# A change to a kernel

A Trainium2 kernel in Tile for eight cores. Each change is traced through the code before it is run; then its result is given, and at the end why.

## The inputs

From the reference program:

~~~python
D_MODEL = 1024
BATCH = 1
SEQ = 256
DEPTH = 2
GRID_W = 64
CTX_LEN = 256
LN_EPS = 1e-5
HEAD_DIM = 64
N_HEADS_A = D_MODEL // (2 * HEAD_DIM)
V_DIM = 2 * HEAD_DIM
QK_W = N_HEADS_A * 2 * HEAD_DIM
V_W = N_HEADS_A * V_DIM
ATTN_OUT = V_W
ATTN_SCALE = HEAD_DIM ** -0.5
Q_BLOCK = 128
ROPE_BASE = 10000.0
ROPE_AXIS_PAIRS = HEAD_DIM // 4
CHUNK = 128
SGU_GROUPS = 4
SGU_W = D_MODEL // 2
SGU_GC = SGU_W // SGU_GROUPS
AB_IN = 2 * QK_W + V_W + 2 * SGU_W
AB_OUT = ATTN_OUT + SGU_W
AB_SPLITS = [QK_W, 2 * QK_W, 2 * QK_W + V_W, 2 * QK_W + V_W + SGU_W]
POOL_WINDOWS = (2, 4, 8, 16)
N_POOL_GROUPS = len(POOL_WINDOWS)
POOL_W = D_MODEL
POOL_GC = POOL_W // N_POOL_GROUPS
P_HEADS = 8
N_KEYS = 128
N_EXPERTS = N_KEYS * N_KEYS
P_TOPK = 16
D_KEY = 256
D_KEY_HALF = D_KEY // 2
PEER_BLOCK = 128
kernel_name = 'hybrid_diffattn_sgu_pool_peer_trunk'
~~~

The reference program's inputs, by name, type and shape, before any split over the cores:

~~~text
x: bfloat16 [1, 256, 1024]
c: bfloat16 [1, 1024]
ctx: bfloat16 [1, 256, 1024]
c_ctx: bfloat16 [1024]
ada_w: bfloat16 [2, 1024, 6144]
ada_b: bfloat16 [2, 6144]
ln_g: bfloat16 [2, 2, 1024]
ln_b: bfloat16 [2, 2, 1024]
ab_w_in: bfloat16 [1, 1024, 4096]
ab_w_out: bfloat16 [1, 1536, 1024]
diff_lam: bfloat16 [1, 4, 64]
diff_norm_g: bfloat16 [1, 128]
sgu_ln_g: bfloat16 [1, 512]
sgu_ln_b: bfloat16 [1, 512]
sgu_w: bfloat16 [1, 4, 128, 128]
sgu_b: bfloat16 [1, 4, 128]
pool_w_in: bfloat16 [1, 1024, 1024]
pool_w_grp: bfloat16 [1, 4, 256, 256]
pool_scale: bfloat16 [1, 1024]
pool_w_out: bfloat16 [1, 1024, 1024]
peer_wq: bfloat16 [2, 1024, 2048]
peer_keys: bfloat16 [2, 8, 2, 128, 128]
peer_u: bfloat16 [2, 16384, 1024]
peer_v: bfloat16 [2, 16384, 1024]
~~~

## The kernel

This version passes the check below. Parts that the changes do not touch are left out, as marked.

~~~python
import contextlib
import math
import numpy as np
import ml_dtypes
import concourse.bass as bass
from concourse import mybir
import concourse.kernels.custom_comms.mesh as mesh
BF = mybir.dt.bfloat16
F32 = mybir.dt.float32
U16 = mybir.dt.uint16
ACT = mybir.ActivationFunctionType
ALU = mybir.AluOpType
AX = mybir.AxisListType
RG = [list(range(8))]
ALPHA = 4.0 ** 0.25
EPS = 1e-5
LAM_INIT = 0.8 - 0.6 * math.exp(0.0)
# ... lines 18 to 24 stand in the diff
    return {
        "sgu_w": (None, s4, None, None),
        "sgu_b": (None, s4, None),
        "sgu_ln_g": (None, s8),
        "sgu_ln_b": (None, s8),
        "pool_w_in": (None, None, s4),
        "pool_w_grp": (None, s4, None, "hbm"),
        "pool_scale": (None, s8),
        "pool_w_out": (None, s8, None),
# ... lines 34 to 38 left out
def _consts():
# ... lines 40 to 45 left out
    cosT = np.cos(ang).T[idx].astype(np.float32)
    sinT = np.sin(ang).T[idx].astype(np.float32)
# ... lines 48 to 54 left out
    for g, w in enumerate((2, 4, 8, 16)):
# ... lines 56 to 68 left out
def kernel(tc, ins, outs):
    nc = tc.nc
    dr = {k: nc.inline_tensor(np.ascontiguousarray(v), name="c_" + k) for k, v in _consts().items()}
    out = outs[0]
    pid = nc.sync.partition_id()
    V, T, S, G = nc.vector, nc.tensor, nc.scalar, nc.gpsimd
    with contextlib.ExitStack() as st:
# ... lines 76 to 85 left out
        def sb(shape, dt, name, tag=None):
            return P.tile(shape, dt, name=nm(name), tag=tag or name)
        def wk(shape, dt, tag):
            return W2.tile(shape, dt, name=nm(tag), tag=tag)
        def pu(shape, dt=F32):
            return PU.tile(shape, dt, name=nm("pu"), tag="U")
        def pv(shape, dt=F32):
            return PV.tile(shape, dt, name=nm("pv"), tag="V")
        def pt(shape, dt=BF):
            return PT.tile(shape, dt, name=nm("pt"), tag="T")
        def evac(o, i, k):
            if k % 2 == 0:
                V.tensor_copy(o, i)
            else:
                S.copy(o, i)
        hist = []
        SYNC = mybir.DependencyInfo(mybir.DependencyClass.Sync, mybir.DependencyReason.DATA)
        def ld(o, i, after=None, depth=0):
            d = nc.sync.dma_start(o, i).ins
            if after is not None:
                tc.add_manual_dep(d, after.name, SYNC, reason="paced load")
            n = 2
            for x in o.shape:
                n *= x
            if depth:
# ... lines 111 to 117 stand in the diff
            return d
        def bc(ap, n, ax):
            sh = list(ap.shape)
            sh.insert(ax, n)
            return ap.unsqueeze(ax).to_broadcast(sh)
        S.preload_act_table_set(GELU)
        craw = sb([128, 2, 8], BF, "craw")
        ld(craw[:, 0, :], ins["c"][0].rearrange("(p k) -> p k", p=128))
        ld(craw[:, 1, :], ins["c_ctx"][:].rearrange("(p k) -> p k", p=128))
        R2 = sb([128, 16384], BF, "early", "R2")
        R4 = sb([128, 16384], BF, "early2", "R4")
        adv = ins["ada_w"][:].rearrange("l (p k) n -> l p k n", p=128)
        A0a = R2[:, 0:2048].rearrange("p (k n) -> p k n", k=8)
        ld(A0a, adv[0, :, :, bass.ds(pid * 256, 256)])
        cA = sb([128, 128], BF, "cA")
        ld(cA[:], dr["cA"][:])
        ident = cA[:, 0:128]
        brA = sb([12, 128], BF, "brA")
        ld(brA[0:2, :], ins["ada_b"][0, bass.ds(pid * 256, 256)].rearrange("(m p) -> m p", p=128))
        xs = R2[:, 10240:12288].rearrange("p (b d) -> p b d", b=2)
        ld(xs, ins["x"][0].rearrange("(b p) d -> p b d", p=128))
        cs = R2[:, 12288:14336].rearrange("p (b d) -> p b d", b=2)
        ld(cs, ins["ctx"][0].rearrange("(b p) d -> p b d", p=128))
        ld(brA[2:6, :], ins["ada_b"][0, bass.ds(pid * 512 + 2048, 512)].rearrange("(m p) -> m p", p=128))
        ld(brA[6:12, :], ins["ada_b"][1, bass.ds(pid * 768, 768)].rearrange("(m p) -> m p", p=128))
        def tcols(rows, n, name):
            p = pt([128, n])
            T.transpose(p[:], rows, ident[0:n, 0:n])
            c = sb([128, n], F32, name)
            V.tensor_copy(c[:], p[:])
            return c
        wz = sb([128, 512], BF, "wz")
        V.memset(wz[:], 0.0)
        epst = sb([128, 1], F32, "epst")
        V.memset(epst[:], EPS)
        def warm(n):
# ... lines 154 to 160 stand in the diff
        sil = sb([128, 8, 2], BF, "sil")
        V.tensor_scalar(sil[:].rearrange("p k s -> p s k"), th[:], 0.5, None, ALU.mult)
        bA0 = tcols(brA[0:2, :], 2, "bA0")
        def ada(Aw, n, bias, ns, name):
            pm = pv([128, n, ns])
            for m in range(n):
                for k in range(8):
                    T.matmul(pm[:, m, :], Aw[:, k, m * 128:(m + 1) * 128], sil[:, k, 0:ns], start=(k == 0), stop=(k == 7))
            src = sb([128, n, ns], F32, name + "s")
            e = V.tensor_tensor(src[:], pm[:], bc(bias, ns, 2), ALU.add).ins
            M = sb([128, 8, n * ns], F32, name)
            mesh.tile_mesh_allgather_device(tc, M[:], src[:].rearrange("p m s -> p (m s)"), "R p m -> S p R m", replica_groups=RG)
            return M[:].rearrange("p r (m s) -> p (r m) s", s=ns), e
        M0a, ev = ada(A0a, 2, bA0[:], 2, "M0a")
        wv = ins["ab_w_in"][0].rearrange("(k p) n -> p k n", p=128)
        wsg = R2[:, 2048:3072].rearrange("p (k n) -> p k n", k=8)
        ld(wsg[:, :, 0:64], wv[:, :, bass.ds(pid * 64 + 3072, 64)], after=ev)
        ld(wsg[:, :, 64:128], wv[:, :, bass.ds(pid * 64 + 3584, 64)])
        win = R2[:, 3072:6144].rearrange("p (k s n) -> p k s n", k=8, s=3)
        for s in range(2):
            ld(win[:, :, s, :], wv[:, :, bass.ds(pid * 128 + s * 1024, 128)], depth=3)
        cB = sb([128, 128, 16], BF, "cB", "GT")[:].rearrange("p a b -> p (a b)")[:, 0:1280].bitcast(U16)
        ld(cB, dr["cB"][:], depth=3)
# ... lines 184 to 187 left out
        ld(win[:, :, 2, :], wv[:, :, bass.ds(pid * 128 + 2048, 128)], depth=3)
        lamr = sb([128, 4, 64], BF, "lamr")
        ld(lamr[:], ins["diff_lam"][0].partition_broadcast(128), depth=3)
        A0b = R2[:, 6144:10240].rearrange("p (k n) -> p k n", k=8)
        for h in range(4):
            ld(A0b[:, h * 2:h * 2 + 2], adv[0, :, h * 2:h * 2 + 2, bass.ds(pid * 512 + 2048, 512)], depth=3)
        sgw = sb([128, 128], BF, "sgw")
        ld(sgw[:], ins["sgu_w"][0, 0], depth=3)
        sgl = sb([128, 2, 64], BF, "sgl")
        ld(sgl[:, 0, :], ins["sgu_ln_g"][0].partition_broadcast(128), depth=3)
        ld(sgl[:, 1, :], ins["sgu_ln_b"][0].partition_broadcast(128), depth=3)
        brB = sb([67, 128], BF, "brB")
        ld(brB[0:32, :], ins["ln_g"][:].rearrange("l s (k p) -> (l s k) p", p=128), depth=3)
        ld(brB[32:64, :], ins["ln_b"][:].rearrange("l s (k p) -> (l s k) p", p=128), depth=3)
        ld(brB[64:65, :], ins["diff_norm_g"][:], depth=3)
        ld(brB[65:66, :], ins["sgu_b"][0], depth=3)
        ld(brB[66:67, :], ins["pool_scale"][:], depth=3)
# ... lines 205 to 219 stand in the diff
            ld(keys[l][:], ins["peer_keys"][l, 0].rearrange("h k d -> k h d"), depth=3)
# ... lines 221 to 236 stand in the diff
        pwi = R4[:, 6144:8192].rearrange("p (k n) -> p k n", k=8)
        for h in range(2):
# ... lines 239 to 281 stand in the diff
        sqj = sb([128, 128], F32, "sqj")
        pA = pv([128, 2, 128])
# ... lines 284 to 289 stand in the diff
                T.matmul(pqk[:, s, :], win[:, k, s, :], hx[:, k, :], start=(k == 0), stop=(k == 7))
        for b in range(2):
            S.activation(gA[:, b, 64:128], pA[:, b, 64:128], ACT.Gelu_apprx_tanh, accum_out=sst[:, b, 0:1])
            S.activation(gA[:, b, 0:64], pA[:, b, 0:64], ACT.Gelu_apprx_tanh)
            S.activation(sqj[:, 0:64], gA[:, b, 64:128], ACT.Square, accum_out=sst[:, b, 1:2])
        sall = sb([128, 8, 4], F32, "sall")
        mesh.tile_mesh_allgather_device(tc, sall[:], sst[:].rearrange("p b s -> p (b s)"), "R p m -> S p R m", replica_groups=RG)
        S.preload_act_table_set(LN_EXP)
        qk = gd_[:, 512:1024].rearrange("p (s n) -> p s n", s=2)
        S.copy(qk, pqk[:])
        pkc = pv([128, 256])
        for k in range(8):
            T.matmul(pkc[:], win[:, k, 1, :], hc[:, k, :], start=(k == 0), stop=(k == 7))
        prot = pu([128, 512])
        T.matmul(prot[:], rot, qk.rearrange("p s t -> p (s t)"), start=True, stop=True)
        kT = gd_[:, 1024:1536]
        S.copy(kT[:, 0:256], pkc[:])
        t1 = R4[:, 14336:15360].bitcast(F32).rearrange("p (s n) -> p s n", s=2)
        V.tensor_tensor(t1, pqk[:], bc(cosT, 2, 1), ALU.mult)
        t2 = R4[:, 15360:16384].bitcast(F32).rearrange("p (s n) -> p s n", s=2)
        V.tensor_tensor(t2, prot[:].rearrange("p (s t) -> p s t", s=2), bc(sinT, 2, 1), ALU.mult)
        qT = sb([128, 256], BF, "qT")
        V.tensor_tensor(qT[:], t1[:, 0, :], t2[:, 0, :], ALU.add)
        V.tensor_tensor(kT[:, 256:512], t1[:, 1, :], t2[:, 1, :], ALU.add)
        pvv = pt([128, 4, 128], F32)
        for j in range(4):
            src = hc if j < 2 else hx
            for k in range(8):
                T.matmul(pvv[:, j, :], src[:, k, (j % 2) * 128:(j % 2) * 128 + 128], win[:, k, 2, :], start=(k == 0), stop=(k == 7))
        lp = sb([128, 2, 64], F32, "lp")
        G.tensor_tensor(lp[:], lamr[:, 0:4:2, :], lamr[:, 1:4:2, :], ALU.mult)
        iotaE = sb([128, 128, 16], BF, "iotaE")
# ... lines 322 to 327 stand in the diff
        rst = sb([128, 2], F32, "rst")
# ... lines 329 to 354 stand in the diff
        bB = tcols(brB[:], 67, "bB")
# ... lines 356 to 416 stand in the diff
        def rscatter(o, i, stream):
            mesh.tile_mesh_einops_device(tc, o, i, reduce="R p S f -> S p f", op=ALU.add, replica_groups=RG, stream=stream)
        def out_half(chunks, gate, b, hook):
            pfv = pf[:, b].rearrange("p s k t -> p k s t")
            pys = []
            for hh in range(2):
                py = pv([128, 4, 128])
                for d4 in range(4):
                    for ci, (l, r) in enumerate(chunks):
                        T.matmul(py[:, d4, :], l(hh * 4 + d4), r, start=(ci == 0), stop=(ci == len(chunks) - 1))
                    if (hh, d4) == (1, 1):
                        hook()
                pyv = py[:].rearrange("p k (s t) -> p k s t", s=8)
                if hh == 0:
                    for kk in range(4):
                        S.activation(pfv[:, kk], pyv[:, kk], ACT.Identity, scale=gate[:, kk:kk + 1])
                else:
                    V.tensor_tensor(pfv[:, 4:8], pyv, gate[:, 4:8].unsqueeze(2).unsqueeze(3).to_broadcast([128, 4, 8, 16]), ALU.mult)
            rscatter(rs[:, b].rearrange("p k t -> p (k t)"), pf[:, b].rearrange("p s k t -> p s (k t)"), b)
        def out_full(chunks, gate):
            pfs = pf[:].rearrange("p b s k t -> p (b s k t)").rearrange("p (s b k t) -> p s b k t", s=8, b=2, k=8)
            pfv = pfs.rearrange("p s b k t -> p k b s t")
            for d2 in range(4):
                py = pv([128, 2, 256])
                for dd in range(2):
                    for ci, (l, r) in enumerate(chunks):
                        T.matmul(py[:, dd, :], l(d2 * 2 + dd), r, start=(ci == 0), stop=(ci == len(chunks) - 1))
                pyv = py[:].rearrange("p k (b s t) -> p k b s t", b=2, s=8)
                for dd in range(2):
                    k = d2 * 2 + dd
                    if d2 % 2 == 0:
                        S.activation(pfv[:, k], pyv[:, dd], ACT.Identity, scale=gate[:, k:k + 1])
                    else:
                        V.tensor_scalar(pfv[:, k], pyv[:, dd], gate[:, k:k + 1], None, ALU.mult)
            rscatter(rs[:].rearrange("p b k t -> p (b k t)"), pfs.rearrange("p s b k t -> p s (b k t)"), 0)
        zz = sb([128, 2, 2, 8, 16], F32, "zz")
        zc = sb([128, 2, 8, 16], F32, "zc")
        zA = sb([128, 2, 8, 16], F32, "zA")
        xg = sb([128, 2, 8, 16], F32, "xg")
        ho = sb([128, 2, 8, 16], BF, "ho")
        msb = sb([128, 2, 16], F32, "msb")
        rsd = sb([128, 2, 16], F32, "rsd")
        def bcv(ap, n):
            return ap.unsqueeze(1).unsqueeze(3).to_broadcast([128, n, 8, 16])
        def norm_a(res, lo, hi):
            sl = slice(lo, hi)
            n = hi - lo
            V.scalar_tensor_tensor(zz[:, 0, sl], res[:, sl], ALPHA, rs[:, sl], ALU.mult, ALU.add)
            S.activation(zz[:, 1, sl], zz[:, 0, sl], ACT.Square)
            s2 = wk([128, 2, 2, 16], F32, "s2")
            for q in range(2):
                V.tensor_reduce(s2[:, q, 0:n], zz[:, q, sl].rearrange("p b k t -> p b t k"), AX.X, ALU.add)
            pm = pt([128, 2, 2, 16], F32)
            T.matmul(pm[:, :, 0:n], ones[:], s2[:, :, 0:n], start=True, stop=True)
            return pm
        def norm_b(pm, lo, hi, A, B, o):
            sl = slice(lo, hi)
            n = hi - lo
            ms = msb[:, sl]
            V.tensor_copy(ms, pm[:, 0, 0:n])
            m2 = wk([128, 2, 16], F32, "m2")
            V.tensor_tensor(m2[:, 0:n], ms, ms, ALU.mult)
            V.tensor_tensor(m2[:, 0:n], pm[:, 1, 0:n], m2[:, 0:n], ALU.subtract)
            S.activation(rsd[:, sl], m2[:, 0:n], ACT.Ln, bias=epst[:])
            S.activation(rsd[:, sl], rsd[:, sl], ACT.Exp, scale=-0.5)
            sh = [128, n, 8, 16]
            rb = rsd[:, sl].unsqueeze(2).to_broadcast(sh)
# ... lines 484 to 490 stand in the diff
            return H
        def residual(gi, name):
            x = sb([128, 2, 8, 16], F32, name)
            rb = rsd[:].unsqueeze(2).to_broadcast([128, 2, 8, 16])
            G.tensor_tensor(xg[:], zc[:], bcv(lng[:, gi * 8:gi * 8 + 8], 2), ALU.mult)
# ... lines 496 to 510 stand in the diff
            for h in range(2):
# ... lines 512 to 518 stand in the diff
        p = pt([128, 8, 2, 16])
        for k in range(8):
            T.transpose(p[:, k].rearrange("p b t -> p (b t)"), xo32[:, k * 128:(k + 1) * 128], ident[0:32, 0:32])
# ... lines 522 to 528 stand in the diff
            for h in range(2):
                for k in range(8):
                    T.matmul(pq[:, h, :].rearrange("p (r t) -> p r t", r=8), wq[l][:, k, h * 128:h * 128 + 128], H[:, :, k, :], start=(k == 0), stop=(k == 7))
            q = wk([128, 2, 128], BF, "q")
            S.copy(q[:], pq[:])
            s = pv([128, 2, 128])
            for h in range(2):
                T.matmul(s[:, h, :], q[:, h, :], keysT[l][:, h, :], start=True, stop=True)
            return s
        def topk(s):
            tv = wk([128, 2, 16], F32, "tv")
            ti = wk([128, 2, 16], U16, "ti")
            tmp = wk([128, 2, 128], F32, "tmp")
# ... lines 542 to 547 left out
            cand = wk([128, 70], F32, "cand")
            X = wk([128, 70], F32, "X")
            Xe = X[:].bitcast(BF).rearrange("p (n w) -> p n w", w=2)
            Xi = X[:].bitcast(U16).rearrange("p (n w) -> p n w", w=2)
            pi = wk([128, 16], U16, "pi")
            for h in range(2):
                V.max_index(ti[:, h, 0:8], tv[:, h, 0:8], s[:, h, :])
            for (a0, a1, nb, o) in RECT:
                na = a1 - a0
                sh = [128, na, nb]
                V.tensor_tensor(cand[:, o:o + na * nb].rearrange("p (a b) -> p a b", b=nb),
                                tv[:, 0, a0:a1].unsqueeze(2).to_broadcast(sh), tv[:, 1, 0:nb].unsqueeze(1).to_broadcast(sh), ALU.add)
            nb0 = wk([128, 1], F32, "nb0")
            V.tensor_scalar(nb0[:], cand[:, 0:1], -1.0, None, ALU.mult)
            S.activation(Xe[:, :, 0], cand[:], ACT.Exp, bias=nb0[:])
            for h in range(2):
                V.max_index(ti[:, h, 8:16], tv[:, h, 8:16], tmp[:, h, :])
            t8 = wk([128, 2, 8], F32, "t8")
            c2 = wk([128, 70], F32, "c2")
            V.max(t8[:, 0, :], cand[:])
            V.tensor_scalar(pi[:], ti[:, 0, :], 128.0, 128.0, ALU.mult, ALU.add)
            V.match_replace(c2[:], t8[:, 0, :], cand[:], NEG)
            for (a0, a1, nb, o) in RECT:
                na = a1 - a0
                sh = [128, na, nb]
                V.tensor_tensor(Xi[:, o:o + na * nb, 1].rearrange("p (a b) -> p a b", b=nb),
                                pi[:, a0:a1].unsqueeze(2).to_broadcast(sh), ti[:, 1, 0:nb].unsqueeze(1).to_broadcast(sh), ALU.add)
            V.max(t8[:, 1, :], c2[:])
            Y = wk([128, 70], F32, "Y")
            V.scalar_tensor_tensor(Y[:], cand[:], t8[:, 1, 7:8], X[:], ALU.is_ge, ALU.mult)
            y16 = wk([128, 16], F32, "y16")
            Y2 = wk([128, 70], F32, "Y2")
# ... lines 580 to 584 left out
            ab = wk([128, 2, 16], U16, "ab")
            V.tensor_scalar(ab[:, 0, :], yi, 7, None, ALU.logical_shift_right)
            V.tensor_scalar(ab[:, 1, :], yi, 127, None, ALU.bitwise_and)
            Zg = wk([128, 1], F32, "Zg")
            V.tensor_reduce(Zg[:], ye, AX.X, ALU.add)
            PK = wk([128, 3, 16], BF, "PK")
            V.tensor_scalar(PK[:, 0, :], ab[:, 0, :], -1.0, None, ALU.add)
            V.tensor_copy(PK[:, 1, :], ab[:, 1, :])
            V.reciprocal(Zg[:], Zg[:])
            V.tensor_scalar(PK[:, 2, :], ye, Zg[:, 0:1], None, ALU.mult)
            return PK
        def send_picks(PK, b):
            pk = pt([48, 128])
            T.transpose(pk[:], PK[:].rearrange("p x k -> p (x k)"), ident)
            ss = wk([48, 128], BF, "ss")
            S.copy(ss[:], pk[:])
            sd = wk([128, 3, 16], BF, "sd")
            mesh.tile_mesh_alltoall_device(tc, sd[:], ss[:], "R (x k) (S t) -> S (R k) x t", sizes={"k": 16}, replica_groups=RG, stream=b)
            return sd
        def onehots(sd):
            Bo = sb([128, 128, 16], BF, "Bo")
            Ao = sb([128, 128, 16], BF, "Ao")
            sh = [128, 128, 16]
            V.tensor_tensor(Bo[:], iotaE[:], sd[:, 1, :].unsqueeze(1).to_broadcast(sh), ALU.is_equal)
            V.tensor_tensor(Ao[:], iotaE[:], sd[:, 0, :].unsqueeze(1).to_broadcast(sh), ALU.is_equal)
            V.tensor_tensor(Ao[:], Ao[:], sd[:, 2, :].unsqueeze(1).to_broadcast(sh), ALU.mult)
            return Ao, Bo
        def gates(Ao, Bo, b):
            GT = sb([128, 128, 16], BF, "GT")
            for t4 in range(4):
                pG = pv([128, 4, 128])
                for tt in range(4):
                    T.matmul(pG[:, tt, :], Bo[:, :, t4 * 4 + tt], Ao[:, :, t4 * 4 + tt], start=True, stop=True)
                S.copy(GT[:, :, t4 * 4:t4 * 4 + 4].rearrange("p i t -> p t i"), pG[:])
            Gd = wk([128, 8, 256], BF, "Gd")
            mesh.tile_mesh_alltoall_device(tc, Gd[:], GT[:].rearrange("p (S i) t -> p S (i t)", S=8), replica_groups=RG, stream=b)
            return Gd
        def weigh(act, Gd, b):
            for i4 in range(4):
                a = act[:, b, i4 * 4:i4 * 4 + 4, :].rearrange("p i (r t) -> p i r t", r=8)
# ... lines 625 to 631 stand in the diff
                b, i4 = divmod(c, 4)
                p = pu([128, 4, 128])
                for ii in range(4):
                    for k in range(8):
                        T.matmul(p[:, ii, :].rearrange("p (r t) -> p r t", r=8), uT[l][:, i4 * 4 + ii, k, :], H[b][:, :, k, :], start=(k == 0), stop=(k == 7))
                pend.append((p, b, i4))
            def ugelu(n):
                for _ in range(n):
                    p, b, i4 = pend.pop(0)
# ... lines 641 to 674 stand in the diff
            out_half([((lambda d, i=i: vS[l][:, i, d * 128:d * 128 + 128]), act[:, 1, i, :]) for i in range(16)], gate, 1, hook)
# ... lines 676 to 697 stand in the diff
                for k4 in range(4):
# ... lines 699 to 705 stand in the diff
                ld(u1[:, i], uview[1, :, i], after=w0 if i == 0 else None, depth=3)
            queue_u(1, u1)
            load_q(1)
            vS[1] = sb([128, 16, 1024], BF, "vS1", "R4")
            for i in range(6):
                ld(vS[1][:, i], vview[1, :, i], depth=3)
# ... lines 712 to 721 stand in the diff
        pm = norm_a(res, 1, 2)
        norm_b(pm, 1, 2, f1[0], f1[1], ho)
        H = gather("x2H")
        res = residual(1, "x2")
        F(2)
        Hk = sb([128, 2, 16, 128], BF, "Hk", "act")[:, 0].rearrange("p k (r b t) -> p (k r b t)", r=8, b=2).rearrange("p (k r b t) -> p k r b t", k=8, r=8, b=2)
        for b in range(2):
            src = H[:, :, b].rearrange("p r k t -> p k r t")
            hk = V.tensor_copy(Hk[:, 0:4, :, b, :], src[:, 0:4]).ins
            S.copy(Hk[:, 4:8, :, b, :], src[:, 4:8])
        load_v1(6, 10, hk)
        pz = pv([128, 2, 128])
        Hn = Hk.rearrange("p k r b t -> p k (r b t)")
        for a in range(2):
            for k in range(8):
                T.matmul(pz[:, a, :], Hn[:, k, a * 128:a * 128 + 128], Wc[:, k, :], start=(k == 0), stop=(k == 7))
        z2 = sb([128, 2, 128], BF, "z2")
        V.tensor_copy(z2[:], pz[:])
        pm2 = pv([128, 256])
        for a in range(2):
            T.matmul(pm2[:], z2[:, a, :], pmb[:, a, :], start=(a == 0), stop=(a == 1))
        mT = sb([128, 256], BF, "mT")
# ... lines 744 to 754 stand in the diff
        norm_b(pm, 1, 2, lng[:, 24:32], lnb[:, 24:32], ob)
        po_ = pt([128, 2, 128])
        for b in range(2):
            T.transpose(po_[:, b], ob[:, b].rearrange("p k t -> p (k t)"), ident)
        oc = sb([128, 2, 128], BF, "oc", "z2")
        V.tensor_copy(oc[:], po_[:])
        OA = sb([128, 8, 2, 8, 16], BF, "OA", "H")[:].rearrange("p r b k t -> p r b (k t)")
        mesh.tile_mesh_allgather_device(tc, OA.rearrange("p r b f -> p r (b f)"), oc[:].rearrange("p b f -> p (b f)"), "R p f -> S p R f", replica_groups=RG)
        ov = out[0].rearrange("(R b t) (k p) -> k t R b p", b=2, t=16, p=128)
        for k in range(8):
            nc.sync.dma_start(out=ov[k], in_=OA[k * 16:k * 16 + 16])
~~~

## The check

Each version is built for the chip and then run in the instruction-level simulator with its race detector on. The run must end, and the outputs must be finite and agree with the reference within bounds. A version can fail by a data race, a semaphore race, a deadlock, NaN or inf, wrong values, a read of memory that it has not written, or a refusal by the build. The simulator fills memory that was never written with NaN and refuses most reads of bytes that still belong to an earlier tile. Tile gives a tile its slot at its first write; tiles of one tag take their slots in the order in which the code first writes them, while other ready work may be reordered; a deadlock over slots is found when the kernel is built.

## Change 1, to the kernel above

~~~diff
--- before.py
+++ after.py
@@ -18,7 +18,6 @@
 NEG = -3.0e38
 LN_EXP = "natural_log_exp_and_others"
 GELU = "gelu_apprx_tanh_and_others"
-PACE = 1 << 20
 def input_shard_spec():
     s8 = ("core_a", "core_b", "hbm")
     s4 = ("core_a", "core_b")
@@ -111,7 +110,7 @@
                 acc = n
                 for (pd, pn) in reversed(hist):
                     acc += pn
-                    if acc > PACE:
+                    if acc > (depth << 18):
                         tc.add_manual_dep(d, pd.name, SYNC, reason="paced load")
                         break
             hist.append((d, n))
@@ -154,7 +153,7 @@
             p = pt([128, 512], F32)
             for _ in range(n):
                 T.matmul(p[:], wz[:, 0:128], wz[:], start=True, stop=True)
-        warm(9)
+        warm(12)
         th = sb([128, 2, 8], F32, "th")
         S.activation(th[:], craw[:], ACT.Tanh, scale=0.5)
         V.scalar_tensor_tensor(th[:], th[:], 1.0, craw[:], ALU.add, ALU.mult)
@@ -205,15 +204,10 @@
         uview = ins["peer_u"][:].rearrange("l (i p) d -> l p i d", p=128)
         vview = ins["peer_v"][:].rearrange("l (i p) d -> l p i d", p=128)
         R3 = sb([128, 16, 1024], BF, "R3")
-        for i in range(0, 4):
-            ld(R3[:, i], uview[0, :, i], depth=3)
         wo_ = sb([128, 128, 16], BF, "wo_", "Bo")[:].rearrange("p a b -> p (a b)")
         woa = wo_[:, 0:1024]
-        ld(woa, ins["ab_w_out"][0, bass.ds(pid * 128, 128), :], depth=3)
         wob = wo_[0:64, 1024:2048]
-        ld(wob, ins["ab_w_out"][0, bass.ds(pid * 64 + 1024, 64), :], depth=3)
         xo32 = sb([128, 128, 16], BF, "xo32", "Ao")[0:32].rearrange("p a b -> p (a b)")[:, 0:1024]
-        ld(xo32, ins["x"][0, bass.ds(pid * 32, 32), :], depth=3)
         keys, wq = [None, None], [None, None]
         def load_q(l):
             keys[l] = sb([128, 2, 128], BF, "keys%d" % l)
@@ -221,16 +215,14 @@
             wq[l] = sb([128, 8, 256], BF, "wq%d" % l, "wq")
             for h in range(2):
                 ld(wq[l][:, h * 4:h * 4 + 4], ins["peer_wq"][l].rearrange("(k p) n -> p k n", p=128)[:, h * 4:h * 4 + 4], depth=3)
-        for i in range(4, 10):
+        ld(woa, ins["ab_w_out"][0, bass.ds(pid * 128, 128), :], depth=3)
+        ld(wob, ins["ab_w_out"][0, bass.ds(pid * 64 + 1024, 64), :], depth=3)
+        ld(xo32, ins["x"][0, bass.ds(pid * 32, 32), :], depth=3)
+        for i in range(0, 6):
             ld(R3[:, i], uview[0, :, i], depth=3)
         load_q(0)
-        for i in range(10, 16):
+        for i in range(6, 16):
             ld(R3[:, i], uview[0, :, i], depth=3)
-        uT = [None, None]
-        vS = [None, None]
-        vS[0] = sb([128, 16, 1024], BF, "vS0", "R2")
-        for i in range(16):
-            ld(vS[0][:, i], vview[0, :, i], depth=3)
         A1 = R4[:, 0:6144].rearrange("p (k n) -> p k n", k=8)
         for h in range(4):
             ld(A1[:, h * 2:h * 2 + 2], adv[1, :, h * 2:h * 2 + 2, bass.ds(pid * 768, 768)], depth=3)
@@ -239,43 +231,49 @@
             ld(pwi[:, h * 4:h * 4 + 4], ins["pool_w_in"][0].rearrange("(k p) n -> p k n", p=128)[:, h * 4:h * 4 + 4], depth=3)
         pwg = sb([128, 2, 128], BF, "pwg")
         ld(pwg[:], ins["pool_w_grp"][0, 0].rearrange("(k p) n -> p k n", p=128), depth=3)
+        uT = [None, None]
+        vS = [None, None]
+        vS[0] = sb([128, 16, 1024], BF, "vS0", "R2")
         pwo = sb([128, 1024], BF, "pwo")
-        ld(pwo[:], ins["pool_w_out"][0], depth=3)
         pmb = sb([128, 2, 256], BF, "pmb")
-        ld(pmb[:], dr["pool"][bass.ds((pid // 2) * 256, 256), :].rearrange("(k p) n -> p k n", p=128), depth=3)
+        def load_v0(ev):
+            for i in range(16):
+                ld(vS[0][:, i], vview[0, :, i], after=ev if i == 0 else None, depth=4)
+            ld(pwo[:], ins["pool_w_out"][0], depth=2)
+            ld(pmb[:], dr["pool"][bass.ds((pid // 2) * 256, 256), :].rearrange("(k p) n -> p k n", p=128), depth=2)
         fill = []
-        def F(n):
+        def F(n, eng=None):
             for _ in range(min(n, len(fill))):
-                fill.pop(0)()
+                fill.pop(0)(eng)
         def queue_u(l, raw):
             uT[l] = sb([128, 16, 8, 128], BF, "uT_%d" % l, "uT")
-            def chunk(i):
+            def chunk(i, eng):
                 p = pt([128, 8, 128])
                 for k in range(8):
                     T.transpose(p[:, k, :], raw[:, i, k * 128:(k + 1) * 128], ident)
-                evac(uT[l][:, i, :, :], p[:], i)
-            fill.extend([(lambda i=i: chunk(i)) for i in range(16)])
+                evac(uT[l][:, i, :, :], p[:], i if eng is None else eng)
+            fill.extend([(lambda eng, i=i: chunk(i, eng)) for i in range(16)])
         queue_u(0, R3)
         sc1 = sb([128, 8, 2], F32, "sc1")
         hx = R4[:, 10240:12288].rearrange("p (k n) -> p k n", k=8)
         hc = R4[:, 12288:14336].rearrange("p (k n) -> p k n", k=8)
-        pts = []
-        for si, src in enumerate((xs, cs)):
-            for h in range(2):
-                p = (pt if (si, h) == (1, 1) else pu)([128, 4, 256], BF)
+        def xt(si, src, dst):
+            ps_ = []
+            for h in range(2):
+                p = pu([128, 4, 256], BF)
                 for k in range(4):
                     for b in range(2):
                         T.transpose(p[:, k, b * 128:(b + 1) * 128], src[:, b, (h * 4 + k) * 128:(h * 4 + k + 1) * 128], ident)
-                pts.append(p)
-        V.tensor_scalar(sc1[:], M0a[:, 8:16, :], 1.0, None, ALU.add)
-        for si, dst in enumerate((hx, hc)):
+                ps_.append(p)
+            if si == 0:
+                V.tensor_scalar(sc1[:], M0a[:, 8:16, :], 1.0, None, ALU.add)
             for h in range(2):
                 for k in range(h * 4, h * 4 + 4):
-                    p = pts[si * 2 + h]
                     if h == 0:
-                        V.tensor_scalar(dst[:, k, :], p[:, k % 4, :], sc1[:, k, si:si + 1], M0a[:, k, si:si + 1], ALU.mult, ALU.add)
+                        V.tensor_scalar(dst[:, k, :], ps_[h][:, k % 4, :], sc1[:, k, si:si + 1], M0a[:, k, si:si + 1], ALU.mult, ALU.add)
                     else:
-                        S.activation(dst[:, k, :], p[:, k % 4, :], ACT.Identity, bias=M0a[:, k, si:si + 1], scale=sc1[:, k, si:si + 1])
+                        S.activation(dst[:, k, :], ps_[h][:, k % 4, :], ACT.Identity, bias=M0a[:, k, si:si + 1], scale=sc1[:, k, si:si + 1])
+        xt(0, xs, hx)
         gd_ = wk([128, 8, 256], BF, "Gd")[:].rearrange("p a b -> p (a b)")
         gA = gd_[:, 0:512].bitcast(F32).rearrange("p (b n) -> p b n", b=2)
         sst = sb([128, 2, 2], F32, "sst")
@@ -284,6 +282,7 @@
         for b in range(2):
             for k in range(8):
                 T.matmul(pA[:, b, :], hx[:, k, b * 128:b * 128 + 128], wsg[:, k, :], start=(k == 0), stop=(k == 7))
+        xt(1, cs, hc)
         pqk = pv([128, 2, 256])
         for s in range(2):
             for k in range(8):
@@ -322,6 +321,15 @@
         G.tensor_copy(iotaE[:], bc(iota, 16, 2))
         ones = sb([128, 128], F32, "ones")
         G.memset(ones[:], 1.0 / 1024)
+        def fold(gi, sc, sh, name):
+            A = sb([128, 8], F32, name + "A")
+            B = sb([128, 8], F32, name + "B")
+            s1 = wk([128, 8], F32, "fs")
+            G.tensor_scalar(s1[:], sc, 1.0, None, ALU.add)
+            G.tensor_tensor(A[:], lng[:, gi * 8:gi * 8 + 8], s1[:], ALU.mult)
+            G.tensor_tensor(B[:], lnb[:, gi * 8:gi * 8 + 8], s1[:], ALU.mult)
+            G.tensor_tensor(B[:], B[:], sh, ALU.add)
+            return A[:], B[:]
         aoT = sb([128, 2, 8, 16], BF, "aoT")
         asc = sb([128, 8, 512], BF, "asc", "act")
         ssq = sb([128, 2], F32, "ssq")
@@ -329,26 +337,78 @@
         Z = sb([128, 2, 2], F32, "Z")
         mx = sb([128, 4], F32, "mx")
         rz = sb([128, 2, 2], F32, "rz")
-        for b in range(2):
-            for m in range(2):
-                pS = pu([128, 512])
-                T.matmul(pS[:], qT[m * 64:m * 64 + 64, b * 128:b * 128 + 128], kT[m * 64:m * 64 + 64, :], start=True, stop=True)
-                c = b * 2 + m
-                V.tensor_reduce(mx[:, c:c + 1], pS[:], AX.X, ALU.max)
-                V.tensor_scalar(mx[:, c:c + 1], mx[:, c:c + 1], -0.125, None, ALU.mult)
-                S.activation(asc[:, b * 4 + m], pS[:], ACT.Exp, bias=mx[:, c:c + 1], scale=0.125, accum_out=Z[:, b, m:m + 1])
-            if b == 0:
-                vv = gd_[:, 1536:2048].rearrange("p (s n) -> p s n", s=4)
-                ls = sb([128, 2], F32, "ls")
-                V.tensor_reduce(ls[:], lp[:], AX.X, ALU.add)
-                le = sb([128, 2], F32, "le")
-                S.activation(le[:], ls[:], ACT.Exp)
-                lam = sb([128, 1], F32, "lam")
-                V.scalar_tensor_tensor(lam[:], le[:, 0:1], LAM_INIT, le[:, 1:2], ALU.add, ALU.subtract)
-        S.copy(vv, pvv[:])
+        def score(b, m):
+            pS = pu([128, 512])
+            T.matmul(pS[:], qT[m * 64:m * 64 + 64, b * 128:b * 128 + 128], kT[m * 64:m * 64 + 64, :], start=True, stop=True)
+            c = b * 2 + m
+            V.tensor_reduce(mx[:, c:c + 1], pS[:], AX.X, ALU.max)
+            V.tensor_scalar(mx[:, c:c + 1], mx[:, c:c + 1], -0.125, None, ALU.mult)
+            S.activation(asc[:, c], pS[:], ACT.Exp, bias=mx[:, c:c + 1], scale=0.125, accum_out=Z[:, b, m:m + 1])
         sm = sb([128, 2, 2], F32, "sm")
         svr = sb([128, 2], F32, "svr")
         srs = sb([128, 2], F32, "srs")
+        ls = sb([128, 2], F32, "ls")
+        le = sb([128, 2], F32, "le")
+        lam = sb([128, 1], F32, "lam")
+        po = [None, None]
+        o32 = sb([128, 2, 2, 128], F32, "o32", "zz")
+        def pv_mm(b, m, eng):
+            c = b * 2 + m
+            if m == 0:
+                po[b] = pv([128, 2, 128])
+            pT = pt([128, 4, 128])
+            for jj in range(4):
+                T.transpose(pT[:, jj, :], asc[:, c, jj * 128:(jj + 1) * 128], ident)
+            aT = asc[:, 4 + c].rearrange("p (j n) -> p j n", j=4)
+            if eng == 0:
+                V.tensor_copy(aT, pT[:])
+            else:
+                S.copy(aT, pT[:])
+            for jj in range(4):
+                T.matmul(po[b][:, m, :], aT[:, jj, :], vv[:, jj, :], start=(jj == 0), stop=(jj == 3))
+        def combine(b):
+            V.reciprocal(rz[:, b], Z[:, b])
+            V.tensor_tensor(rz[:, b, 1:2], rz[:, b, 1:2], lam[:], ALU.mult)
+            V.tensor_scalar(o32[:, b, 1], po[b][:, 1, :], rz[:, b, 1:2], None, ALU.mult)
+            V.scalar_tensor_tensor(o32[:, b, 0], po[b][:, 0, :], rz[:, b, 0:1], o32[:, b, 1], ALU.mult, ALU.subtract)
+            S.activation(sqj[:], o32[:, b, 0], ACT.Square, accum_out=ssq[:, b:b + 1])
+            S.activation(rst[:, b:b + 1], ssq[:, b:b + 1], ACT.Ln, bias=epst[:], scale=1.0 / 128)
+            S.activation(rst[:, b:b + 1], rst[:, b:b + 1], ACT.Exp, scale=-0.5)
+        ao = sb([128, 2, 128], BF, "ao")
+        def att_out(b):
+            V.tensor_scalar(ao[:, b], o32[:, b, 0], rst[:, b:b + 1], None, ALU.mult)
+            pT = pt([128, 4, 2, 16])
+            T.transpose(pT[:].rearrange("p s b t -> p (s b t)"), ao[:, b], ident)
+            V.tensor_scalar(aoT[:].rearrange("p b s t -> p s b t")[:, b * 4:b * 4 + 4], pT[:], ng8[:, 0:1], None, ALU.mult)
+        score(0, 0)
+        vv = gd_[:, 1536:2048].rearrange("p (s n) -> p s n", s=4)
+        score(0, 1)
+        S.copy(vv, pvv[:])
+        V.tensor_reduce(ls[:], lp[:], AX.X, ALU.add)
+        S.activation(le[:], ls[:], ACT.Exp)
+        V.tensor_reduce(sm[:].rearrange("p b s -> p (b s)"), sall[:].rearrange("p r m -> p m r"), AX.X, ALU.add)
+        V.tensor_scalar(sm[:], sm[:], 1.0 / 512, None, ALU.mult)
+        V.tensor_tensor(svr[:], sm[:, :, 0], sm[:, :, 0], ALU.mult)
+        V.tensor_tensor(svr[:], sm[:, :, 1], svr[:], ALU.subtract)
+        S.activation(srs[:], svr[:], ACT.Ln, bias=epst[:])
+        S.activation(srs[:], srs[:], ACT.Exp, scale=-0.5)
+        score(1, 0)
+        score(1, 1)
+        V.scalar_tensor_tensor(lam[:], le[:, 0:1], LAM_INIT, le[:, 1:2], ALU.add, ALU.subtract)
+        vbs = []
+        for b in range(2):
+            vl = wk([128, 64], F32, "vl")
+            G.tensor_scalar(vl[:], gA[:, b, 64:128], sm[:, b, 0:1], srs[:, b:b + 1], ALU.subtract, ALU.mult)
+            G.tensor_tensor(vl[:], vl[:], sgl[:, 0, :], ALU.mult)
+            vb = wk([128, 64], BF, "vb")
+            G.tensor_tensor(vb[:], vl[:], sgl[:, 1, :], ALU.add)
+            vbs.append(vb)
+        pv_mm(0, 0, 0)
+        pv_mm(0, 1, 0)
+        p = pt([128, 128])
+        T.transpose(p[:], sgw[:], ident)
+        sgwT = sb([128, 128], BF, "sgwT")
+        S.copy(sgwT[:], p[:])
         bA = tcols(brA[:], 12, "bA")
         M0b_, _ = ada(A0b, 4, bA[:, 2:6], 1, "M0b")
         M0b = M0b_[:, :, 0]
@@ -356,61 +416,26 @@
         lng, lnb = bB[:, 0:32], bB[:, 32:64]
         ngc, sgb, psc = bB[:, 64:65], bB[:, 65:66], bB[:, 66:67]
         ng8 = sb([128, 1], F32, "ng8")
-        G.tensor_scalar(ng8[:], ngc, 1.0 - LAM_INIT, None, ALU.mult)
-        p = pt([128, 128])
-        T.transpose(p[:], sgw[:], ident)
-        sgwT = sb([128, 128], BF, "sgwT")
-        V.tensor_copy(sgwT[:], p[:])
-        po = pv([128, 2, 128])
+        V.tensor_scalar(ng8[:], ngc, 1.0 - LAM_INIT, None, ALU.mult)
+        f0 = fold(0, M0b[:, 16:24], M0b[:, 8:16], "f0")
         psg = pv([128, 2, 64])
-        ao = sb([128, 2, 128], BF, "ao")
-        pT2 = [None, None]
+        for b in range(2):
+            T.matmul(psg[:, b], sgwT[:], vbs[b][:], start=True, stop=True)
+        pv_mm(1, 0, 0)
+        combine(0)
         g = sb([128, 2, 64], BF, "g")
+        for b in range(2):
+            V.scalar_tensor_tensor(g[:, b], psg[:, b], sgb, gA[:, b, 0:64], ALU.add, ALU.mult)
+        pv_mm(1, 1, 1)
+        pg = pv([64, 8, 2, 16], BF)
+        for b in range(2):
+            T.transpose(pg[:, b * 4:b * 4 + 4].rearrange("p s b t -> p (s b t)"), g[:, b], ident)
+        combine(1)
+        warm(6)
         gT = sb([64, 2, 8, 16], BF, "gT")
-        def att_av(b):
-            e0, e1, a = asc[:, b * 4], asc[:, b * 4 + 1], asc[:, b * 4 + 2]
-            aT = asc[:, b * 4 + 3].rearrange("p (j n) -> p j n", j=4)
-            V.reciprocal(rz[:, b], Z[:, b])
-            V.tensor_tensor(rz[:, b, 1:2], rz[:, b, 1:2], lam[:], ALU.mult)
-            V.tensor_scalar(e1, e1, rz[:, b, 1:2], None, ALU.mult)
-            V.scalar_tensor_tensor(a, e0, rz[:, b, 0:1], e1, ALU.mult, ALU.subtract)
-            pT = pt([128, 4, 128])
-            for j in range(4):
-                T.transpose(pT[:, j, :], a[:, j * 128:(j + 1) * 128], ident)
-            S.copy(aT, pT[:])
-            for j in range(4):
-                T.matmul(po[:, b, :], aT[:, j, :], vv[:, j, :], start=(j == 0), stop=(j == 3))
-            S.activation(sqj[:], po[:, b, :], ACT.Square, accum_out=ssq[:, b:b + 1])
-            S.activation(rst[:, b:b + 1], ssq[:, b:b + 1], ACT.Ln, bias=epst[:], scale=1.0 / 128)
-            S.activation(rst[:, b:b + 1], rst[:, b:b + 1], ACT.Exp, scale=-0.5)
-        def att_out(b):
-            V.tensor_scalar(ao[:, b], po[:, b, :], rst[:, b:b + 1], None, ALU.mult)
-            pT = pt([128, 4, 2, 16])
-            T.transpose(pT[:].rearrange("p s b t -> p (s b t)"), ao[:, b], ident)
-            V.tensor_scalar(aoT[:].rearrange("p b s t -> p s b t")[:, b * 4:b * 4 + 4], pT[:], ng8[:, 0:1], None, ALU.mult)
-        att_av(0)
-        V.tensor_reduce(sm[:].rearrange("p b s -> p (b s)"), sall[:].rearrange("p r m -> p m r"), AX.X, ALU.add)
-        V.tensor_scalar(sm[:], sm[:], 1.0 / 512, None, ALU.mult)
-        V.tensor_tensor(svr[:], sm[:, :, 0], sm[:, :, 0], ALU.mult)
-        V.tensor_tensor(svr[:], sm[:, :, 1], svr[:], ALU.subtract)
-        S.activation(srs[:], svr[:], ACT.Ln, bias=epst[:])
-        S.activation(srs[:], srs[:], ACT.Exp, scale=-0.5)
-        att_av(1)
-        for b in range(2):
-            vl = wk([128, 64], F32, "vl")
-            G.tensor_scalar(vl[:], gA[:, b, 64:128], sm[:, b, 0:1], srs[:, b:b + 1], ALU.subtract, ALU.mult)
-            G.tensor_tensor(vl[:], vl[:], sgl[:, 0, :], ALU.mult)
-            vb = wk([128, 64], BF, "vb")
-            G.tensor_tensor(vb[:], vl[:], sgl[:, 1, :], ALU.add)
-            T.matmul(psg[:, b], sgwT[:], vb[:], start=True, stop=True)
+        for b in range(2):
+            S.copy(gT[:, b], pg[:, :, b])
         att_out(0)
-        for b in range(2):
-            V.scalar_tensor_tensor(g[:, b], psg[:, b], sgb, gA[:, b, 0:64], ALU.add, ALU.mult)
-        pg = pv([64, 8, 2, 16], BF)
-        for b in range(2):
-            T.transpose(pg[:, b * 4:b * 4 + 4].rearrange("p s b t -> p (s b t)"), g[:, b], ident)
-        for b in range(2):
-            S.copy(gT[:, b], pg[:, :, b])
         att_out(1)
         pf = sb([128, 2, 8, 8, 16], BF, "pf")
         rs = sb([128, 2, 8, 16], BF, "rs")
@@ -484,7 +509,7 @@
             V.tensor_tensor(zc[:, sl], zz[:, 0, sl], ms.unsqueeze(2).to_broadcast(sh), ALU.subtract)
             V.tensor_tensor(zA[:, sl], zc[:, sl], bcv(A, n), ALU.mult)
             V.tensor_tensor(zA[:, sl], zA[:, sl], rb, ALU.mult)
-            V.tensor_tensor(o[:, sl], zA[:, sl], bcv(B, n), ALU.add)
+            return V.tensor_tensor(o[:, sl], zA[:, sl], bcv(B, n), ALU.add).ins
         def gather(name):
             H = sb([128, 8, 2, 8, 16], BF, name, "H")
             mesh.tile_mesh_allgather_device(tc, H[:].rearrange("p r b k t -> p r (b k t)"), ho[:].rearrange("p b k t -> p (b k t)"), "R p f -> S p R f", replica_groups=RG, stream=2)
@@ -496,15 +521,6 @@
             G.tensor_tensor(xg[:], xg[:], rb, ALU.mult)
             G.tensor_tensor(x[:], xg[:], bcv(lnb[:, gi * 8:gi * 8 + 8], 2), ALU.add)
             return x
-        def fold(gi, sc, sh, name):
-            A = sb([128, 8], F32, name + "A")
-            B = sb([128, 8], F32, name + "B")
-            s1 = wk([128, 8], F32, "fs")
-            G.tensor_scalar(s1[:], sc, 1.0, None, ALU.add)
-            G.tensor_tensor(A[:], lng[:, gi * 8:gi * 8 + 8], s1[:], ALU.mult)
-            G.tensor_tensor(B[:], lnb[:, gi * 8:gi * 8 + 8], s1[:], ALU.mult)
-            G.tensor_tensor(B[:], B[:], sh, ALU.add)
-            return A[:], B[:]
         keysT = [None, None]
         def prep_keys(l):
             p = pt([128, 2, 128])
@@ -512,7 +528,6 @@
                 T.transpose(p[:, h, :], keys[l][:, h, :], ident)
             keysT[l] = sb([128, 2, 128], BF, "keysT%d" % l)
             V.tensor_copy(keysT[l][:], p[:])
-        f0 = fold(0, M0b[:, 16:24], M0b[:, 8:16], "f0")
         out_full([((lambda d: woa[:, d * 128:d * 128 + 128]), aoT[:].rearrange("p b s t -> p (b s t)")),
                   ((lambda d: wob[:, d * 128:d * 128 + 128]), gT[:].rearrange("p b s t -> p (b s t)"))], M0b[:, 0:8])
         xr = sb([128, 2, 8, 16], F32, "xr")
@@ -522,7 +537,7 @@
         V.tensor_copy(xr[:].rearrange("p b k t -> p k b t"), p[:])
         res = xr
         prep_keys(0)
-        F(4)
+        F(8)
         RECT = ((0, 2, 16, 0), (2, 8, 5, 32), (8, 16, 1, 62))
         def scores(l, H):
             pq = pv([128, 2, 128])
@@ -625,7 +640,7 @@
                 g = Gd[:].rearrange("p r (i t) -> p i r t", i=16)[:, i4 * 4:i4 * 4 + 4]
                 w = V.tensor_tensor(a, a, g, ALU.mult).ins
             return w
-        def peer(l, H, res, gate, mid, after_g):
+        def peer(l, H, res, gate, mid):
             act = sb([128, 2, 16, 128], BF, "actp", "act")
             pend = []
             def umm(c):
@@ -641,34 +656,36 @@
                     S.activation(act[:, b, i4 * 4:i4 * 4 + 4, :], p[:], ACT.Gelu_apprx_tanh)
             s0 = scores(l, H[0])
             s1 = scores(l, H[1])
-            F(16)
             PK0 = topk(s0)
-            for c in range(3):
-                umm(c)
+            umm(0)
+            umm(1)
             sd0 = send_picks(PK0, 0)
             PK1 = topk(s1)
+            umm(2)
             S.preload_act_table_set(GELU)
-            ugelu(3)
+            ugelu(1)
+            F(16, 1)
+            ugelu(2)
             umm(3)
+            ugelu(1)
+            sd1 = send_picks(PK1, 1)
             umm(4)
-            sd1 = send_picks(PK1, 1)
-            ugelu(2)
             Ao, Bo = onehots(sd0)
+            ugelu(1)
             umm(5)
             ugelu(1)
             Gd0 = gates(Ao, Bo, 0)
             umm(6)
             ugelu(1)
-            mid()
             Ao, Bo = onehots(sd1)
-            Gd1 = gates(Ao, Bo, 1)
             umm(7)
             ugelu(1)
+            Gd1 = gates(Ao, Bo, 1)
             S.preload_act_table_set(LN_EXP)
-            w0 = weigh(act, Gd0, 0)
-            after_g(w0)
+            weigh(act, Gd0, 0)
+            w1 = weigh(act, Gd1, 1)
+            mid(w1)
             out_half([((lambda d, i=i: vS[l][:, i, d * 128:d * 128 + 128]), act[:, 0, i, :]) for i in range(16)], gate, 0, lambda: None)
-            weigh(act, Gd1, 1)
             st = {}
             def hook():
                 st["pm"] = norm_a(res, 0, 1)
@@ -676,22 +693,23 @@
             return st["pm"]
         def mix_norm(res, f, gi, name, nf):
             pm = norm_a(res, 0, 2)
-            norm_b(pm, 0, 2, f[0], f[1], ho)
+            ev = norm_b(pm, 0, 2, f[0], f[1], ho)
             H = gather(name + "H")
             x = residual(gi, name)
-            F(nf)
+            nf(ev)
             return x, [H[:, :, 0], H[:, :, 1]]
-        res, H = mix_norm(res, f0, 0, "x1", 3)
         st2 = {}
-        def mid0():
+        def fill0(ev):
+            load_v0(ev)
             M1_, _ = ada(A1, 6, bA[:, 6:12], 1, "M1")
             M1 = st2["M1"] = M1_[:, :, 0]
+            F(4)
             wT = R4[:, 8192:10240].rearrange("p (c d) -> p c d", c=2)
             for c in range(2):
                 p = pt([128, 8, 128])
                 for k in range(8):
                     T.transpose(p[:, k, :], pwi[:, k, c * 128:c * 128 + 128], ident)
-                S.copy(wT[:, c, :], p[:].rearrange("p k d -> p (k d)"))
+                evac(wT[:, c, :], p[:].rearrange("p k d -> p (k d)"), c)
             Wc = st2["Wc"] = sb([128, 8, 128], BF, "Wc")
             for hh in range(2):
                 p = pt([128, 4, 128], F32)
@@ -699,7 +717,10 @@
                     k = hh * 4 + k4
                     for c in range(2):
                         T.matmul(p[:, k4, :], wT[:, c, k * 128:k * 128 + 128], pwg[:, c, :], start=(c == 0), stop=(c == 1))
-                S.copy(Wc[:, hh * 4:hh * 4 + 4, :], p[:])
+                evac(Wc[:, hh * 4:hh * 4 + 4, :], p[:], hh)
+            st2["f1"] = fold(1, M1[:, 8:16], M1[:, 0:8], "f1")
+            st2["f2"] = fold(2, M1[:, 32:40], M1[:, 24:32], "f2")
+        res, H = mix_norm(res, f0, 0, "x1", fill0)
         def load_u1(w0):
             u1 = sb([128, 16, 1024], BF, "u1", "R3")
             for i in range(16):
@@ -712,10 +733,8 @@
         def load_v1(lo, hi, after):
             for i in range(lo, hi):
                 ld(vS[1][:, i], vview[1, :, i], after=after if i == lo else None, depth=3)
-        pm = peer(0, H, res, M0b[:, 24:32], mid0, load_u1)
-        M1, Wc = st2["M1"], st2["Wc"]
-        f1 = fold(1, M1[:, 8:16], M1[:, 0:8], "f1")
-        f2 = fold(2, M1[:, 32:40], M1[:, 24:32], "f2")
+        pm = peer(0, H, res, M0b[:, 24:32], load_u1)
+        M1, Wc, f1, f2 = st2["M1"], st2["Wc"], st2["f1"], st2["f2"]
         norm_b(pm, 0, 1, f1[0], f1[1], ho)
         F(4)
         prep_keys(1)
@@ -744,11 +763,10 @@
         V.tensor_scalar(mT[:], pm2[:], psc, None, ALU.mult)
         out_full([((lambda d: pwo[:, d * 128:d * 128 + 128]), mT[:])], M1[:, 16:24])
         F(5)
-        res, H = mix_norm(res, f2, 2, "x1", 2)
+        res, H = mix_norm(res, f2, 2, "x1", lambda ev: (load_v1(10, 16, ev), F(4)))
         def nothing(*a):
             pass
-        load_v1(10, 16, None)
-        pm = peer(1, H, res, M1[:, 40:48], nothing, nothing)
+        pm = peer(1, H, res, M1[:, 40:48], nothing)
         ob = ho
         norm_b(pm, 0, 1, lng[:, 24:32], lnb[:, 24:32], ob)
         pm = norm_a(res, 1, 2)
~~~

### Trace

1. The hunks in order.
 - `PACE` is removed and the pacing test becomes `acc > (depth << 18)`.
 - `warm(9)` becomes `warm(12)`, on a T-tag bank.
 - The loads of `woa`, `wob`, `xo32`, `R3` and `load_q(0)` are reordered. The `vS[0]`, `pwo` and `pmb` loads move into `load_v0`.
 - `F` and `chunk` gain an engine argument.
 - `xt` takes U banks for `xs` and `cs` separately, and `xt(1)` moves behind the `pA` matmuls.
 - `fold` moves up.
 - Attention is rewritten with `score`, `pv_mm`, `combine` and `att_out`; `o32` takes tag "zz", and there are two V tiles `po[b]`.
 - `norm_b` returns its last instruction. `F(4)` becomes `F(8)`.
 - `peer` is reordered. `mid0` becomes `fill0`, and `f1`, `f2` are folded there. The `load_v1(10, 16, …)` call moves into a lambda.

2. Pacing. An `R3` row is 2·128·1024 = 262144 bytes. At depth 3 the limit is 786432, so a load sums 262144, 524288, 786432, 1048576 and depends on the third load back. Depth 4 gives 1048576, and depth 2 gives 524288. Every dependency that this test adds points at an earlier `hist` entry, so the test can form no cycle of loads. The only printed use of `PACE` is the replaced one.

3. `load_v0`. Does `vS0` (tag R2) land on bytes still wanted? R2 holds `A0a`, `wsg`, `win`, `A0b`, `xs` and `cs`. Their last reads are in `ada`, `xt`, `pA`, `pqk`, `pkc` and `pvv`. `load_v0(ev)` runs in `fill0`, traced after all of them, with its first load also behind the `ho` write. Readers follow: `vS[0]` in `out_half`, `pwo` and `pmb` in the mixing part after `peer(0)`. Each is written under its own name before its read.

4. `xt(0)` takes two U tiles of 4·256·2 = 2048 bytes, one bank each, and `xt(1)` two more. `sc1` is written in the `si == 0` call, before any read. With only two U slots, `xt(1)`'s transposes would wait for the `hx` writes, which need `M0a` and `sc1` but nothing from `xt(1)`. `pA` reads `hx` and `wsg` only; `pkc` and `pvv` read `hc`, after `xt(1)`. This order holds.

5. Names in closures. `fold` reads `lng`, `lnb`: first call is `f0 = fold(0, …)`, after `lng, lnb = bB…`, and `M0b` is set earlier. `pv_mm` reads `vv`, named before the first `pv_mm`. `combine` reads `rst`, `ssq`, `sqj` and `lam`, and `lam` is written before `combine(0)`. `att_out` reads `ng8`, written before. No name is met unset.

6. Attention indices. `score(b,m)` writes `asc[:, c]`, c = 0, 1, 2, 3. `pv_mm` writes `asc[:, 4 + c]`, 4 to 7, within 8 rows of 512 = 4·128. The numbers: the old code formed e0·rz0 − e1·rz1·lam and multiplied by v; the new one forms po0·rz0 − po1·(rz1·lam). This is the same value by linearity. `ssq` then sums `o32` squared, and `att_out` scales `o32` by `rst`. The scale `1/128` and `ng8` are unchanged. Values agree up to bf16 rounding of unnormalised exponentials, which lie in (0, 1].

7. PSUM groups. `po[b]` holds two accumulation groups in one bank: m = 0 finishes its jj = 0..3 before m = 1 starts. The Trainium skill's PSUM page states that `first_mm` clears bits and not data, so the finished m = 0 half survives. No matmul returns to it. `combine` reads each `po` tile only through V; the `scalar_tensor_tensor` has one PSUM input, `po[b][:, 0, :]`, and `o32[:, b, 1]` comes from SBUF. Legal.

8. V slots, count unseen. First writes run `po[0]`, the `M0b` bank, `psg`, `po[1]`, `pg`. The `M0b` bank is freed at once by the bias add. With two slots, could `po[1]` wait for ever on `po[0]`? `po[0]` is freed by `combine(0)`, which needs `po[0]`, `Z`, `lam` and `rz`. On V the only operation of `pv_mm(1,0)` in front of it is the `aT` copy, fed by transposes issued before the blocked matmul. `pg` then needs `psg`, freed by `g`, which is traced before. There is no cycle.

9. T slots. `pvv` is freed by `S.copy(vv, pvv[:])`, which needs the two scores ahead of it on S, and those need `qT` and `kT` only. The `pT` tiles come after it in code. `warm(6)` writes a T tile nobody reads, as the first `warm` does; its last accessor is its own matmul, so its release waits on PE alone.

10. `vbs` keeps two `vb` tiles until the `psg` matmuls. If the work pool gave only one slot, `vb` 1 would wait for `psg`'s first matmul, which needs `vb` 0 and `sgwT`. GpSimd would stall there, and the `M0b` allgather and `fold(0, …)`, traced behind it, are not needed by `psg`. `ng8` now runs on V, so `att_out`, which reads it, does not wait on GpSimd for it. It closes for any slot count.

11. `o32` with "zz": 2·2·128·4 = 2048 bytes, and `zz` is 2·2·8·16·4 = 2048. `o32` is last read in `att_out(1)`. `zz` is first written in `norm_a`, after `out_full` has consumed `aoT`. No overlap in life, no growth.

12. Does any `umm` read an unwritten `uT` row? Layer 0: `F(8)` gives rows 0–7, `F(4)` in `fill0` gives 8–11. `umm(0)` reads 0–3, `umm(1)` 4–7 and `umm(2)` 8–11. `F(16, 1)` then pops 4, giving 12–15, and `umm(3)` follows. Layer 1: F(4)+F(2)+F(5)+F(4) = 15 rows by `umm(2)`, which needs 12, and `F(16, 1)` adds the last. Just enough in layer 0.

13. `pend`: pops are 1+2+1+1+1+1+1 = 8 for eight `umm`. The most outstanding is three, after `umm(2)`, equal to the old maximum. Even with two U slots `umm(2)` would wait on the first gelu, which on S follows `send_picks`' copy and `topk(s1)`; the PE work those need is already issued. `PK1`'s Exp is traced before the GELU preload, and Ln/Exp come after the LN_EXP one. The copies in `F(16, 1)` need no particular set by the tables listed as filler.

14. `Gd0`, `Gd1` both live until `weigh`; earlier, too, `Gd1` was made before `weigh(act, Gd0, 0)`. The first "Gd" tile, `gd_`, is done by `g` and `pv_mm(1,1)`. `Ao`/`Bo` of the second `onehots` follow the matmuls of `gates(Ao, Bo, 0)`.

15. `mid(w1)` loads `u1` into R3: the last R3 reader is `F(16, 1)`, traced earlier. `vS1` into R4: the last R4 reads are `wT` in `fill0`. `wq1` replaces `wq0` after `scores`. `uT_1` is first written after `umm(7)`. `load_v1` covers 0–5, 6–9 and 10–15, so all 16 rows are loaded before `out_half` of layer 1.

16. `fill0`: `A1`, `pwi`, `pwg` are loaded far earlier. `wT` at 8192:10240 touches neither `hx` nor `pwi`. The `M1` allgather now falls between the `x1` gather and the first alltoall, the same on every core. The mesh code and its semaphores are not printed, so no fault can be read from that.

17. Weighing. No step reached a fault. The riskiest new access is `umm(2)` reading `uT` rows 8–11 ahead of `F(16, 1)`; `F(4)` in `fill0` after `F(8)` closes it. Next is the `po[1]` slot wait, closed by `combine(0)` not depending on it. What remains is the unseen mesh collective code and the pool counts. The version is expected to pass.

Verdict before the run: it passes the check (chance of passing: 80 in 100).

### Result

The version passed the check.

## Why change 1 passed

A near version read memory that it had not written, or went out of bounds:

~~~text
concourse.bass_interp.WorkerFailure: Worker process crashed during simulation: 1 (exit code 1), 2 (exit code 1), 3 (exit code 1), 4 (exit code 1), 5 (exit code 1), 6 (exit code 1), 7 (exit code 1), 8 (exit code 1)
Worker 1 raised RuntimeError: Attempt to read data for sbuf tensor uT_0_30_243 (id: 32) accessed memory that's uninitialized
(The other workers' errors are in this exception's `raised`, and on stderr.)
~~~

From that version to this one:

~~~diff
--- before.py
+++ after.py
@@ -704,5 +704,5 @@
             M1_, _ = ada(A1, 6, bA[:, 6:12], 1, "M1")
             M1 = st2["M1"] = M1_[:, :, 0]
-            F(3)
+            F(4)
             wT = R4[:, 8192:10240].rearrange("p (c d) -> p c d", c=2)
             for c in range(2):
~~~

The easiest place to break was the count of `uT` rows at `umm(2)` in layer 0. Tile orders reads after writes traced earlier, so a row must be produced before the `umm` that reads it in code order. The change moves the full drain behind three matmul blocks: `umm(0)`, `umm(1)`, `umm(2)`, then `ugelu(1)` and `F(16, 1)`.

Since `umm(c)` takes `i4` from `divmod(c, 4)` and reads `uT[l][:, i4 * 4 + ii, k, :]`, `umm(2)` reads rows 8 to 11. `F(8)` after `prep_keys(0)` writes rows 0 to 7, and `F(4)` inside `fill0` writes 8 to 11, exactly enough. Rows 12 to 15 come from `F(16, 1)`, ahead of `umm(3)`.

In the near version that line was `F(3)`. Only 11 rows existed, so row 11 was still unwritten when `umm(2)` read it. The message names `uT_0_30_243`, layer 0's tile, as uninitialized. It names neither the row nor the reading instruction; by the count, row 11 in `umm(2)` is the only such read, since `F(16, 1)` writes the rest before `umm(3)`. The rule comes from the code's order together with the checker's refusal of unwritten memory. Layer 1 has 4 + 2 + 5 + 4 = 15 rows by then.

On a chip. No chip run of this version is shown, and a pass in the simulator leaves that open.

The trace in hindsight. Step 12 decided it: 8 + 4 = 12 rows against the 12 that `umm(2)` needs, called "Just enough in layer 0", and step 17 ranked this access first. The near version's failure confirms that the margin is zero.

Step 16 is right about the `M1` allgather: the old `mid0` ran after both `send_picks` calls and `gates(Ao, Bo, 0)`, and the new position precedes the first alltoall. Step 15 is false in "`load_v1` covers 0–5": the loop over `range(6)` in `load_u1` loads those rows, and `load_v1` covers only 6 to 9 and 10 to 15. Its conclusion that all 16 rows are loaded still holds. No other number recounts differently.

Steps 4, 8, 9, 10 and 13 argued over pool slot counts that are left out, and step 16 over unprinted mesh code. The passing run settles the deadlock and semaphore doubts for this build in the checker.

To carry over. When queued fill work is drained later than its first consumers, count the chunks produced in code order before each consumer, per layer, against the highest row it reads.
